# A change to a kernel

A Trainium2 kernel in raw Bass. Each change is traced through the code before it is run; then its result is given, and at the end why.

## The inputs

From the reference program:

~~~python
D_MODEL = 1024
BATCH = 1
SEQ = 256
DEPTH = 2
MEM_LEN = 256
HEAD_DIM = 64
N_SELF_HEADS = 12
N_KV_HEADS_SWA = 3
N_CROSS_HEADS = 4
SWA_WINDOW = 128
BLOCK = 128
ROPE_THETA = 10000.0
D_FF = 3584
N_EXPERTS = 8
TOP_K = 2
RMS_EPS = 1e-6
N_MIXERS = 2
MAX_START = 4096
SELF_W = N_SELF_HEADS * HEAD_DIM
KV_W_SWA = N_KV_HEADS_SWA * HEAD_DIM
CROSS_W = N_CROSS_HEADS * HEAD_DIM
IN_W_SWA = SELF_W + 2 * KV_W_SWA + CROSS_W
IN_W_SB = 3 * SELF_W + CROSS_W
MIX_W = SELF_W + CROSS_W
kernel_name = "hybrid_swa_stickbreak_memx_moe"
_drawn_inputs = setup_inputs
def setup_inputs(seed: int = 0) -> dict:
    key = jax.random.key(seed)
    ks = jax.random.split(key, 32)
    f32 = jnp.float32
    def nrm(k, shape, fan_in):
        return jax.random.normal(k, shape, f32) * (fan_in ** -0.5)
    def gain(k):
        return 1.0 + 0.05 * jax.random.normal(k, (D_MODEL,), f32)
    x = jax.random.normal(ks[0], (BATCH, SEQ, D_MODEL), f32)
    mem = jax.random.normal(ks[1], (BATCH, MEM_LEN, D_MODEL), f32)
    start = jax.random.randint(ks[2], (BATCH, 1), 0, MAX_START, dtype=jnp.int32)
    positions = start + jnp.arange(SEQ, dtype=jnp.int32)[None, :]
    return {
        "x": x,
        "mem": mem,
        "positions": positions,
        "l0_attn_pre_g": gain(ks[3]),
        "l0_mem_g": gain(ks[4]),
        "l0_w_in": nrm(ks[5], (D_MODEL, IN_W_SWA), D_MODEL),
        "l0_w_mem_kv": nrm(ks[6], (D_MODEL, 2 * CROSS_W), D_MODEL),
        "l0_sinks": 0.5 * jax.random.normal(ks[7], (N_SELF_HEADS,), f32),
        "l0_w_out": nrm(ks[8], (MIX_W, D_MODEL), MIX_W),
        "l0_attn_post_g": gain(ks[9]),
        "l0_ffn_pre_g": gain(ks[10]),
        "l0_w_gate": nrm(ks[11], (D_MODEL, D_FF), D_MODEL),
        "l0_w_up": nrm(ks[12], (D_MODEL, D_FF), D_MODEL),
        "l0_w_down": nrm(ks[13], (D_FF, D_MODEL), D_FF),
        "l0_ffn_post_g": gain(ks[14]),
        "l1_attn_pre_g": gain(ks[15]),
        "l1_mem_g": gain(ks[16]),
        "l1_w_in": nrm(ks[17], (D_MODEL, IN_W_SB), D_MODEL),
        "l1_w_mem_kv": nrm(ks[18], (D_MODEL, 2 * CROSS_W), D_MODEL),
        "l1_w_out": nrm(ks[19], (MIX_W, D_MODEL), MIX_W),
        "l1_attn_post_g": gain(ks[20]),
        "l1_ffn_pre_g": gain(ks[21]),
        "l1_w_router": nrm(ks[22], (D_MODEL, N_EXPERTS), D_MODEL),
        "l1_w_gate": nrm(ks[23], (N_EXPERTS, D_MODEL, D_FF), D_MODEL),
        "l1_w_up": nrm(ks[24], (N_EXPERTS, D_MODEL, D_FF), D_MODEL),
        "l1_w_down": nrm(ks[25], (N_EXPERTS, D_FF, D_MODEL), D_FF),
        "l1_ffn_post_g": gain(ks[26]),
    }
def setup_inputs(seed=0):
    import zlib
    import numpy as np
    out = dict(_drawn_inputs(seed))
    spreads = {}
    factors = {'l1_mem_g': 8.0}
    for name, (base, spread) in spreads.items():
        noise = np.random.default_rng([zlib.crc32(name.encode()), seed]).standard_normal(out[name].shape)
        drawn = base * np.exp(spread * noise) if base else spread * noise
        out[name] = __import__('jax').numpy.asarray(drawn.astype(out[name].dtype))
    for name, factor in factors.items():
        out[name] = (out[name] * factor).astype(out[name].dtype)
    return out
~~~

## The kernel

This version passes the check below. Parts that the changes do not touch are left out, as marked.

~~~python
from contextlib import ExitStack
import concourse.bass as bass
from concourse import mybir
P = 128
D = 1024
KD = D // P
S = 256
NT = S // P
HD = 64
NH = 12
NKV = 3
NC = 4
GQ = NH // NKV
MEM = 256
FF = 3584
FB = 512
NB = FF // FB
CB = FB // P
# ... lines 19 to 27 left out
PW = KD * FB // 2
RAW = 6
CUT = 3
NPC = 6 * NB
# ... lines 32 to 43 left out
TP2 = 0.0019350051879882812
TP3 = TWO_PI - TP1 - TP2
ROUND = 12582912.0
ALU = mybir.AluOpType
ACT = mybir.ActivationFunctionType
AX = mybir.AxisListType
F32 = mybir.dt.float32
F32R = mybir.dt.float32r
BF16 = mybir.dt.bfloat16
I32 = mybir.dt.int32
U32 = mybir.dt.uint32
NORMS = ["l0_mem_g", "l0_attn_pre_g", "l0_attn_post_g", "l0_ffn_pre_g", "l1_mem_g", "l0_ffn_post_g",
         "l1_attn_pre_g", "l1_attn_post_g", "l1_ffn_pre_g", "l1_ffn_post_g"]
MEM0, PRE0, POST0, FPRE0, MEM1, FPOST0, PRE1, POST1, FPRE1, FPOST1 = range(len(NORMS))
NORM_ORDER = [(MEM0, 0), (MEM0, 1), (PRE0, 0), (PRE0, 1), (POST0, 0), (FPRE0, 0), (POST0, 1), (FPRE0, 1),
              (MEM1, 0), (MEM1, 1), (FPOST0, 0), (PRE1, 0), (FPOST0, 1), (PRE1, 1),
              (POST1, 0), (FPRE1, 0), (POST1, 1), (FPRE1, 1), (FPOST1, 0), (FPOST1, 1)]
NORM_COUNT = {x: n + 1 for n, x in enumerate(NORM_ORDER)}
NG = 2
PAIRS = (4, 5, 0, 1, 2, 3)
PAIR_COUNT = {p: n + 1 for n, p in enumerate(PAIRS)}
PAIR_BEFORE = {p: PAIRS[n - 2] for n, p in enumerate(PAIRS) if n >= 2}
MIX1 = (6, 4)
STORES = (((0, D),), ((0, D // 2), (D // 2, D)))
TURN = (1, 1, 4, 4, 4, 4, 0, 7)
USED_TURN = 27
class Banks:
    def __init__(self, filled, drained):
        self.filled, self.drained = filled, drained
        self.count = [0] * len(filled)
        self.at = {}
    def fill(self, label, bank, j=0):
        n = self.count[bank]
        self.count[bank] += 1
        self.at[label] = (bank, n + 1)
        return self.drained[bank], n + j * TURN[bank]
    def full(self, label, j=0):
        bank, n = self.at[label]
        return self.filled[bank], n + j * TURN[bank]
    def empty(self, label, j=0):
        bank, n = self.at[label]
        return self.drained[bank], n + j * TURN[bank]
    def full_sem(self, label):
        return self.filled[self.at[label][0]]
    def empty_sem(self, label):
        return self.drained[self.at[label][0]]
def trunk(nc, t):
    with ExitStack() as ctx:
        def sb(name, shape, dt=F32):
            return ctx.enter_context(nc.sbuf_tensor(name, shape, dt))
        def sem(name):
            return ctx.enter_context(nc.semaphore(name))
# ... lines 96 to 98 left out
        x_hi = sb("x_hi", [P, KD, S], F32R)
        x_lo = sb("x_lo", [P, KD, S], F32R)
        h_hi = sb("h_hi", [P, 2, FB], F32R)
        h_lo = sb("h_lo", [P, 2, FB], F32R)
# ... lines 103 to 107 left out
        mixT = sb("mixT", [P, KD, S])
# ... lines 109 to 119 left out
        before = work[:, P:2 * P]
# ... lines 121 to 138 left out
        wr = sb("wr", [P, KD, NE])
# ... lines 140 to 170 left out
        psum = ctx.enter_context(nc.psum_tensor("psum", [P, 8, 512], F32))
        memT = reg_a[:, :].rearrange("p (k s) -> p k s", k=KD)
        xT = reg_b[:, :].rearrange("p (k s) -> p k s", k=KD)
# ... lines 174 to 186 left out
        qcT = mixT[:, 6:8, :]
        kdup = mixT[:, 0:3, :].rearrange("p k s -> p (k s)").rearrange("p (t g u c) -> p t g u c", t=NT, g=NKV, u=2)
# ... lines 189 to 194 left out
        row_parts = [x[0:1, :, :].rearrange("p u c -> p (u c)") for x in (h_hi, h_lo)]
# ... lines 196 to 207 left out
        rows = mixT[:, :, :].rearrange("p (t a) s -> p t (a s)", t=NT)
# ... lines 209 to 220 left out
        def bank(b, lo=0, hi=512):
            return psum[:, b, lo:hi]
# ... lines 223 to 227 left out
        used = sem("used")
# ... lines 229 to 258 left out
        def cols(w, lo, hi):
            w = w.rearrange("(k p) n -> p k n", p=P)
            return [w[:, 4 * half:4 * half + 4, lo:hi] for half in range(2)]
        def down_rows(w, b):
            w = w[b * FB:(b + 1) * FB, :].rearrange("(p c) n -> p c n", c=CB)
            return [w[:, 2 * half:2 * half + 2, :] for half in range(2)]
        pieces = []
        for b in range(NB + 1):
            pieces += [(kind, b, half) for kind in "gu" for half in range(2) if b < NB]
            pieces += [("d", b - 1, half) for half in range(2) if b >= 1]
        place = {x: n for n, x in enumerate(pieces)}
# ... lines 270 to 275 left out
        for lo, hi in IN0:
            loads += cols(t["l0_w_in"], lo, hi)
        for lo in (0, 512):
            loads += cols(t["l0_w_out"], lo, lo + 512)
        FFN0 = len(loads)
        for kind, b, half in pieces:
            if kind == "d":
                loads.append(down_rows(t["l0_w_down"], b)[half])
            else:
                loads.append(cols(t["l0_w_gate" if kind == "g" else "l0_w_up"], b * FB, (b + 1) * FB)[half])
# ... lines 286 to 291 left out
        loads += [cols(t["l1_w_out"], lo, lo + 512)[half] for half in range(2) for lo in (0, 512)]
# ... lines 293 to 304 left out
        def cut0_parts(i):
            lo, hi = CUT0_COLS[i]
            return [x[:, CUT0_SLOT[i], lo:hi] for x in (w_hi, w_lo)]
        def cut0_raw(i):
            lo, hi = CUT0_COLS[i]
            return raw[:, (2 + i) % RAW, 0:hi - lo]
        def cut1_load(i):
            return FFN0 + NPC + 2 + min(i, CUT1 - 2)
        def cut1_cols(i):
            h = PW // 2
            return {CUT1 - 2: slice(0, h), CUT1 - 1: slice(h, PW)}.get(i, slice(0, PW))
        def cut1_parts(i):
            return [x[:, CUT1_SLOT[i], cut1_cols(i)] for x in (w_hi, w_lo)]
        def mix1(k, cs):
            if k < 4:
                return x_hi[:, k, cs], x_lo[:, k, cs]
            r = slice((k - 4) % 2 * S + (cs.start or 0), (k - 4) % 2 * S + (cs.stop or S))
            return h_hi[:, (k - 4) // 2, r], h_lo[:, (k - 4) // 2, r]
# ... lines 323 to 326 left out
        def _(pe):
            n_raw = [0]
            class Block:
                def __init__(self, w=FB, halves=range(2)):
# ... lines 331 to 337 left out
                def at(self, k, lo, hi):
                    return raw_at(self.n + k // 4, 4, self.w)[:, k % 4, lo:hi]
# ... lines 340 to 345 left out
            def end(ins, label):
                ins.then_inc(bk.full_sem(label), 1)
            def turn(norm, tag, banks, tiles=range(NT), src=xn):
                for tt in tiles:
                    pe.wait_ge(scaled, NORM_COUNT[norm, tt])
                    for hf in range(2):
# ... lines 352 to 357 left out
                        end(ins, label)
# ... lines 359 to 363 left out
            def memory_kv(layer, srcT, banks):
# ... lines 365 to 367 left out
                for half in range(2):
                    w.landed(half)
                    for tt in range(NT):
                        pe.wait_ge(*bk.empty(("mem0T", tt, half)))
                    ks = range(4 * half, 4 * half + 4)
                    for c in range(2):
                        for k in ks:
                            ins = pe.matmul(bank(banks[0], c * S, (c + 1) * S), w.at(k, c * P, (c + 1) * P),
                                            srcT[:, k, :], start=(c == 0 and k == 0),
                                            stop=(k == KD - 1), skip_group_check=True)
                    if half == 1:
                        end(ins, ("kmT", layer))
                    for tt in range(NT):
                        for k in ks:
                            ins = pe.matmul(bank(banks[1], tt * 256, (tt + 1) * 256),
                                            srcT[:, k, tt * P:(tt + 1) * P], w.at(k, 256, 512),
                                            start=(tt == 0 and k == 0), stop=(k == KD - 1),
                                            skip_group_check=True)
                    if half == 0:
                        turn(PRE0, "x0T", (0, 1, 2, 3))
                end(ins, ("vm", layer))
                w.done(("vm", layer))
            def thrice(out, x, w, first, last):
                pe.matmul(out, x[0], w[0], start=first, stop=False, skip_group_check=True)
                pe.matmul(out, x[0], w[1], start=False, stop=False, skip_group_check=True)
                return pe.matmul(out, x[1], w[0], start=False, stop=last, skip_group_check=True)
            n_used = [0]
            def wait_cut0(i):
                pe.wait_ge(lo_ok, i + 1)
            def in_block(tag, banks, i, half):
                wait_cut0(i + half)
                w = [y.rearrange("p (c n) -> p c n", c=4) for y in cut0_parts(i + half)]
                for tt in range(NT):
                    label = ("in", tag, tt)
                    if half == 0:
                        begin(label, banks[tt])
                    for c in range(4):
                        k = 4 * half + c
                        ins = thrice(bank(banks[tt], 0, 384), [y[:, k, tt * P:(tt + 1) * P] for y in (x_hi, x_lo)],
                                     [y[:, c, :] for y in w], k == 0, k == KD - 1)
                    if half == 1:
                        end(ins, label)
                if half == 0:
                    ins.then_inc(used, 1)
                    n_used[0] += 1
                    cut0_free[i] = (used, n_used[0])
                else:
                    cut0_free[i + 1] = bk.full(("in", tag, NT - 1))
            def memory_queries(c):
                if c == 0:
                    begin(("qcT", 0), 7)
                for k in range(KD):
# ... lines 420 to 422 left out
                    ins = thrice(bank(7, c * S, (c + 1) * S), w, [y[:, k, :] for y in (x_hi, x_lo)],
                                 c == 0 and k == 0, k == KD - 1)
                if c == 1:
                    end(ins, ("qcT", 0))
                    cut0_free[6] = cut0_free[7] = bk.full(("qcT", 0))
            def turn_queries(tag, tt, b):
# ... lines 429 to 433 left out
                end(ins, label)
            def turn_keys(tt, b):
# ... lines 436 to 440 left out
                end(ins, ("kT", tt))
            def scores(u, layer, i, tt, q, k, keys):
                lo, hi = keys
                masked = layer == 0 and i < NKV
                K = hi - lo
                for b in range(2):
                    begin(("s", u, b), 2 * (u % 2) + b)
                    if masked:
                        pe.matmul(bank(2 * (u % 2) + b, 0, 2 * K).rearrange("p (h k) -> p h k", h=2), ident_b[:, :],
                                  band_b[:, 2 * P - K:2 * P].unsqueeze(1).to_broadcast((P, 2, K)),
                                  start=True, stop=False, skip_group_check=True)
                for s2 in range(2):
                    for b in range(2):
                        r = slice(HD * b, HD * b + HD)
                        kc = k[r, i if layer == 0 and i < NKV else s2, lo:hi]
                        qc = q[r, (2 * i if i < NKV else 0) + s2, tt * P:(tt + 1) * P]
                        ins = pe.matmul(bank(2 * (u % 2) + b, s2 * K, (s2 + 1) * K), qc, kc,
                                        start=not masked, stop=True, skip_group_check=True)
                        if s2 == 1:
                            end(ins, ("s", u, b))
            def turn_probs(u, nk):
                pe.wait_ge(norm_ok, u + 1)
                for b in range(2):
# ... lines 464 to 468 left out
                    end(ins, ("pT", u, b))
            def weigh(u, i, nk, val, kt0, bb=None):
                bb = 6 + u % 2 if bb is None else bb
                begin(("o", u), bb)
                for b in range(2):
                    pe.wait_ge(*bk.empty(("pT", u, b)))
                for s2 in range(2):
                    for b in range(2):
                        h = (0 if i < NKV else 2 * s2 + b) * HD + (i * HD if i < NKV else 0)
                        for kt in range(nk):
                            ins = pe.matmul(psum[HD * b:HD * b + HD, bb, s2 * P:(s2 + 1) * P],
                                            val[:, kt0 + kt, h:h + HD], probsT(u)[:, b, s2, kt, :],
                                            start=(kt == 0), stop=(kt == nk - 1), skip_group_check=True)
                end(ins, ("o", u))
            def weigh_unit(unit):
                u, i, keys, val, kt0 = (unit[x] for x in (0, 2, 6, 7, 8))
                weigh(u, i, (keys[1] - keys[0]) // P, val, kt0)
            def turn_unit(unit):
                u, keys = unit[0], unit[6]
                turn_probs(u, (keys[1] - keys[0]) // P)
            def mix_part(layer, tt, w, ks, b):
                for hf in w:
                    label = ("mix", layer, tt, hf)
                    if ks[0] == 0:
                        begin(label, b + hf)
                    for k in ks:
                        ins = pe.matmul(bank(b + hf), mixT[:, k, tt * P:(tt + 1) * P], w[hf].at(k, 0, FB),
                                        start=(k == 0), stop=(k == KD - 1))
                    if ks[-1] == KD - 1:
                        end(ins, label)
                        if tt == NT - 1:
                            w[hf].done(label)
            pe.wait_ge(ones_ok, 1)
            pe.wait_ge(gain_row_in[MEM0], 16)
            for hf in range(2):
                begin(("gain", MEM0, hf), 6 + hf)
                ins = pe.matmul(bank(6 + hf), ones[0:1, :], gains[0:1, MEM0, hf * 512:(hf + 1) * 512],
                                start=True, stop=True)
                end(ins, ("gain", MEM0, hf))
            pe.wait_ge(row_hi, 2)
            pe.wait_ge(row_lo, 1)
            for hf in range(2):
                begin(("gain", PRE0, hf), 4 + hf)
                for n, x in enumerate(row_parts):
                    ins = pe.matmul(bank(4 + hf), ones_r, x[:, hf * 512:(hf + 1) * 512],
                                    start=(n == 0), stop=(n == 1), skip_group_check=True)
                end(ins, ("gain", PRE0, hf))
            pe.wait_ge(ident_ok, 1)
            turn(MEM0, "mem0T", (0, 1, 2, 3))
            memory_kv(0, memT, (6, 7))
            turned("x0T")
# ... lines 520 to 556 left out
            head_k, memory_k = range(2 * NKV), range(2 * NKV, KD)
# ... lines 558 to 571 left out
            mix_part(0, 1, {1: w[1]}, range(KD - 1), 2)
            turn(FPRE0, "f0T", (4, 5, 6, 7), [0])
            mix_part(0, 1, {1: w[1]}, [KD - 1], 2)
            rot = [0]
            def gate_up(kind, b, tt, halves=range(2), cs=range(4)):
# ... lines 577 to 580 left out
                for half in halves:
# ... lines 582 to 584 left out
                    for c in cs:
                        k = 4 * half + c
                        x = [y[:, k, tt * P:(tt + 1) * P] for y in (x_hi, x_lo)]
                        ins = thrice(bank(bk.at[label][0]), x, [y[:, c, :] for y in w], k == 0, k == KD - 1)
                    if half == 0 and tt == NT - 1:
                        ins.then_inc(used, 1)
                        n_used[0] += 1
                        cut_free[m] = (used, n_used[0])
                if 1 in halves:
                    end(ins, label)
                    if tt == NT - 1:
                        cut_free[m] = bk.full(label)
            def turn_hidden(b, tt):
                pe.wait_ge(*bk.empty(("u0", b, tt)))
                begin(("h0T", b, tt), 7)
                for c in range(CB):
                    ins = pe.transpose(bank(7, c * P, (c + 1) * P), hid0[:, b % 2, tt, c * P:(c + 1) * P],
                                       ident[:, :])
                end(ins, ("h0T", b, tt))
            def down(b, tt):
                if b == 0:
                    for hf in range(2):
                        begin(("y0", tt, hf), 2 * tt + hf)
                pe.wait_ge(*bk.empty(("h0T", b, tt)))
                for half in range(2):
                    m = place["d", b, half]
                    pe.wait_ge(lo_ok, CUT0 + m + 1)
                    w = cut_at(m, "d")
                    for hf in range(2):
                        for c in range(2):
                            cc = 2 * half + c
                            h = [y[:, tt, cc * P:(cc + 1) * P] for y in (h_hi, h_lo)]
                            ins = thrice(bank(2 * tt + hf), h, [y[:, c, hf * 512:(hf + 1) * 512] for y in w],
                                         b == 0 and cc == 0, b == NB - 1 and cc == CB - 1)
                        if b == NB - 1 and half == 1:
                            end(ins, ("y0", tt, hf))
                    if tt == NT - 1:
                        if b == NB - 1 and half == 1:
                            cut_free[m] = bk.full(("y0", tt, 1))
                        else:
                            ins.then_inc(used, 1)
                            n_used[0] += 1
                            cut_free[m] = (used, n_used[0])
            for b in range(NB):
                if b == 0:
                    for half in range(2):
                        pe.wait_ge(*bk.empty(("f0T", 0, half)))
                        gate_up("g", b, 0, [half])
                    gate_up("u", b, 0, [0], (0, 1))
                    turn(FPRE0, "f0T", (4, 5, 6, 7), [1])
                    gate_up("u", b, 0, [0], (2, 3))
                    for half in range(2):
                        pe.wait_ge(*bk.empty(("f0T", 1, half)))
                        gate_up("g", b, 1, [half])
                    gate_up("u", b, 1, [0])
                    gate_up("u", b, 0, [1])
                    gate_up("u", b, 1, [1])
                    continue
                gate_up("g", b, 0)
                turn_hidden(b - 1, 0)
                gate_up("g", b, 1)
                turn_hidden(b - 1, 1)
                gate_up("u", b, 0)
                gate_up("u", b, 1)
                if b >= 1:
                    down(b - 1, 0)
                    if b == NB - 1:
                        turn_hidden(b, 0)
                    down(b - 1, 1)
            turn_hidden(NB - 1, 1)
            turn(MEM1, "mem1T", (4, 5, 6, 4), src=memb)
            down(NB - 1, 0)
            down(NB - 1, 1)
# ... lines 658 to 661 left out
            for c in range(2):
                for k in range(KD):
                    ins = pe.matmul(bank(4, c * S, (c + 1) * S), w.at(k, c * P, (c + 1) * P), memT[:, k, :],
                                    start=(k == 0), stop=(k == KD - 1))
            end(ins, ("kmT", 1))
            turn(PRE1, "x1T", (0, 1, 2, 3), [0])
            begin(("vm", 1), 5)
            for tt in range(NT):
                if tt == 1:
                    turn(PRE1, "x1T", (0, 1, 2, 3), [1])
                for k in range(KD):
                    ins = pe.matmul(bank(5, tt * 256, (tt + 1) * 256), memT[:, k, tt * P:(tt + 1) * P],
                                    w.at(k, 256, 512), start=(k == 0), stop=(k == KD - 1))
            end(ins, ("vm", 1))
# ... lines 676 to 679 left out
            def rows3(label, b, tt, i, lo, hi):
                begin(label, b)
                for k in range(KD):
                    if k % 4 == 0:
                        wait_cut1(i + k // 4)
                    w = [y[:, k % 4, lo:hi] for y in cut1_at(i + k // 4, 4)]
                    x = [y[:, k, tt * P:(tt + 1) * P] for y in (x_hi, x_lo)]
                    ins = thrice(bank(b, 0, hi - lo), x, w, k == 0, k == KD - 1)
                end(ins, label)
            def cols3(label, b, i, los, split):
                begin(label, b)
                for n, lo in enumerate(los):
                    for k in range(KD):
# ... lines 693 to 695 left out
                        w = [y[:, c, lo:lo + P] for y in cut1_at(m, split)]
                        ins = thrice(bank(b, n * S, (n + 1) * S), w, [y[:, k, :] for y in (x_hi, x_lo)],
                                     k == 0, k == KD - 1)
                end(ins, label)
            HEAD_CUT = {("q", 2): 2, ("k", 2): 3, ("q", 0): 6, ("k", 0): 7, ("q", 1): 8, ("k", 1): 9}
            def head_cols_in(kind, g, b):
                i = HEAD_CUT[kind, g]
                cols3((kind, g), b, i, (0, 128), KD)
                cut1_free[i] = bk.full((kind, g))
            def stick_scores(p):
                for b in range(2):
                    bb = 2 * (p % 2) + b
                    begin(("z", p, b), bb)
                    r = slice(HD * b, HD * b + HD)
                    pe.matmul(bank(bb, 0, 256), kT[r, p, 0:P], qT[r, p, :], start=True, stop=False,
                              skip_group_check=True)
                    ins = pe.matmul(bank(bb, 256, 384), kT[r, p, P:2 * P], qT[r, p, P:2 * P], start=False,
                                    stop=False, skip_group_check=True)
                    end(ins, ("z", p, b))
            def stick_sum(p):
                pe.wait_ge(soft_b, PAIR_COUNT[p])
                for b in range(2):
                    bb = 2 * (p % 2) + b
                    begin(("zc", p, b), bb)
                    pe.matmul(bank(bb, 0, 256), upper_neg[:, :], soft[:, p % 2, b, 0:256], start=False,
                              stop=False, skip_group_check=True)
                    pe.matmul(bank(bb, P, 2 * P), ones_neg[:, :], soft[:, p % 2, b, 256:384], start=False,
                              stop=False, skip_group_check=True)
                    ins = pe.matmul(bank(bb, 256, 384), upper_neg[:, :], soft[:, p % 2, b, 256:384],
                                    start=False, stop=True, skip_group_check=True)
                    end(ins, ("zc", p, b))
            def stick_weigh(p, bb):
                pe.wait_ge(stick_b, PAIR_COUNT[p])
                begin(("os", p), bb)
                for b in range(2):
                    h = (2 * p + b) * HD
                    o = psum[HD * b:HD * b + HD, bb, :]
                    pe.matmul(o[:, 0:256], v[:, 0, h:h + HD], stick[:, p % 2, b, 0:256], start=True,
                              stop=False, skip_group_check=True)
                    ins = pe.matmul(o[:, P:2 * P], v[:, 1, h:h + HD], stick[:, p % 2, b, 256:384],
                                    start=False, stop=True, skip_group_check=True)
                end(ins, ("os", p))
# ... lines 738 to 779 left out
            def mix_part1(tt, hf, ks):
# ... lines 781 to 783 left out
                for k in ks:
# ... lines 785 to 790 left out
                    ins = thrice(bank(MIX1[tt] + hf), mix1(k, slice(tt * P, (tt + 1) * P)),
# ... lines 792 to 794 left out
            def mix_late(tt):
                for k in (2, 3):
                    drained_all(("os", k))
                    for hf in range(2):
                        ins = mix_part1(tt, hf, (k,))
                        if k == 3:
                            end(ins, ("mix", 1, tt, hf))
# ... lines 802 to 807 left out
            ins.then_inc(used, 1)
            n_used[0] += 1
            cut1_free[12] = (used, n_used[0])
# ... lines 811 to 819 left out
            ins.then_inc(used, 1)
            n_used[0] += 1
            cut1_free[13] = (used, n_used[0])
# ... lines 823 to 826 left out
            def keep_running(n):
                pe.wait_ge(drained[1], bk.count[1])
                for _ in range(n):
                    pe.matmul(bank(1), h_hi[:, 0, 0:P], h_hi[:, 1, :],
                              start=True, stop=True, skip_group_check=True)
# ... lines 832 to 834 left out
            for tt in range(NT):
# ... lines 836 to 838 left out
                for k in range(KD):
                    ins = pe.matmul(bank(0, tt * NE, (tt + 1) * NE), xT[:, k, tt * P:(tt + 1) * P],
                                    wr[:, k, :], start=(k == 0), stop=(k == KD - 1))
                if tt == 0:
                    keep_running(3)
            end(ins, ("logits",))
# ... lines 845 to 852 left out
            end(ins, ("rank",))
            def gather(labels, waits):
                for hf in range(2):
                    s, n = waits[hf]
                    pe.wait_ge(s, n)
                    for c in range(4):
                        k = 4 * hf + c
                        for tt in range(NT):
                            ins = pe.matmul(bank(4 + hf, c * P, (c + 1) * P), rows[:, tt, k * P:(k + 1) * P],
                                            pick[:, tt, :], start=(tt == 0), stop=(tt == NT - 1))
                    end(ins, labels[hf])
# ... lines 864 to 872 left out
            def expert_job(j, last):
# ... lines 874 to 878 left out
                def use(ins, m):
                    ins.then_inc(used, 1)
                    n_used[0] += 1
                    job_free[m] = n_used[0]
# ... lines 883 to 885 left out
                def expert_rows(kind, b):
# ... lines 887 to 889 left out
                    for half in range(2):
# ... lines 891 to 894 left out
                        for c in range(4):
                            k = 4 * half + c
                            ins = thrice(bank(bb), (picked_hi[:, k, :], picked_lo[:, k, :]),
                                         [y[:, c, :] for y in w], k == 0, k == KD - 1)
                        if half == 0:
                            use(ins, m)
                    end(ins, label)
                    job_free[m] = label
                def expert_turn(b):
                    jbegin(("T", b), 7)
                    pe.wait_ge(*bk.empty(("u", b), j))
                    for c in range(CB):
                        ins = pe.transpose(bank(7, c * P, (c + 1) * P), hid1[:, b % 2, c * P:(c + 1) * P],
                                           ident[:, :])
                    end(ins, ("T", b))
                def expert_down(b, half):
                    if b == 0 and half == 0:
                        for hf in range(2):
                            jbegin(("y", hf), hf)
                    if half == 0:
                        pe.wait_ge(*bk.empty(("T", b), j))
                    m = place["d", b, half]
                    w = jcut(m, "d")
                    for hf in range(2):
                        for c in range(2):
                            cc = 2 * half + c
                            h = [y[:, b % 2, cc * P:(cc + 1) * P] for y in (h_hi, h_lo)]
                            ins = thrice(bank(hf), h, [y[:, c, hf * 512:(hf + 1) * 512] for y in w],
                                         b == 0 and cc == 0, b == NB - 1 and cc == CB - 1)
                        if b == NB - 1 and half == 1:
                            end(ins, ("y", hf))
                    if b == NB - 1 and half == 1:
                        job_free[m] = ("y", 1)
                    else:
                        use(ins, m)
                def next_rows():
                    pe.wait_ge(rows_in, 16 * j + 16)
                    for hf in range(2):
                        jbegin(("gather", hf), 4 + hf)
                        for c in range(4):
                            k = 4 * hf + c
                            ins = pe.transpose(bank(4 + hf, c * P, (c + 1) * P), x_rows[:, k * P:(k + 1) * P],
                                               ident[:, :])
                        end(ins, ("gather", hf))
                for b in range(NB):
                    expert_rows("g", b)
                    if last and b == 0:
                        pe.wait_ge(pick_last_ok, 1)
                        begin(("pickT",), 6)
                        for tt in range(NT):
                            ins = pe.transpose(bank(6, tt * P, (tt + 1) * P), pick_last[:, tt, :], ident[:, :])
                        end(ins, ("pickT",))
                    if b >= 1:
                        expert_turn(b - 1)
                    expert_rows("u", b)
                    if b >= 1:
                        expert_down(b - 1, 0)
                        if b == NB - 1:
                            expert_turn(b)
                            if not last:
                                next_rows()
                        expert_down(b - 1, 1)
                expert_down(NB - 1, 0)
                expert_down(NB - 1, 1)
                if not last:
                    return
                pe.wait_ge(*bk.empty(("pickT",)))
                def others(tt, first):
                    pe.wait_ge(whole_lo, tt + 1)
                    for hf in range(2):
                        b = 2 + 2 * tt + hf
                        if first:
                            jbegin(("back", tt, hf), b)
                        for n, x in enumerate(whole_parts):
                            ins = pe.matmul(bank(b), ident_r, x[:, tt, hf * 512:(hf + 1) * 512],
                                            start=(first and n == 0), stop=(not first and n == 1),
                                            skip_group_check=True)
                        if not first:
                            end(ins, ("back", tt, hf))
                def own(tt, first):
                    for hf in range(2):
                        b, cs = 2 + 2 * tt + hf, slice(hf * 512, (hf + 1) * 512)
                        if first:
                            jbegin(("back", tt, hf), b)
                        pe.wait_ge(y_hi_ok, hf + 1)
                        pe.matmul(bank(b), pickT[:, tt, :], y_parts[0][:, cs],
                                  start=first, stop=False, skip_group_check=True)
                        pe.wait_ge(*bk.empty(("y", hf), j))
                        ins = pe.matmul(bank(b), pickT[:, tt, :], y_parts[1][:, cs],
                                        start=False, stop=not first, skip_group_check=True)
                        if not first:
                            end(ins, ("back", tt, hf))
# ... lines 987 to 998 left out
        def _(act):
# ... lines 1000 to 1010 left out
            def drain_turned(tag, dst, tiles=range(NT)):
                for tt in tiles:
                    label = (tag, tt, 0)
                    copy(label, dst[:, 0:4, tt * P:(tt + 1) * P],
                         bank(bk.at[label][0]).rearrange("p (c s) -> p c s", c=4))
# ... lines 1016 to 1033 left out
            def mixed(u, i, tt):
                copy(("o", u), mixT[:, 2 * i:2 * i + 2, tt * P:(tt + 1) * P],
                     bank(bk.at["o", u][0], 0, 256).rearrange("p (c s) -> p c s", c=2))
# ... lines 1037 to 1072 left out
            def raise_turned(tag, tt):
                for hf in range(2):
                    label = (tag, tt, hf)
                    raise_part(label, x_hi[:, 4 * hf:4 * hf + 4, tt * P:(tt + 1) * P],
                               bank(bk.at[label][0]).rearrange("p (c s) -> p c s", c=4))
# ... lines 1078 to 1105 left out
            def queries_in(tag, tt):
                label = ("qT", tag, tt)
                c0 = 0 if tag == "a" else 3
                copy(label, qT[:, c0:c0 + 3, tt * P:(tt + 1) * P],
                     bank(bk.at[label][0], 0, 384).rearrange("p (c s) -> p c s", c=3))
            for i in range(CUT, 6):
                cut_high_in(i)
            for tt in range(NT):
                copy(("kT", tt), kT[:, 0:NKV, tt * P:(tt + 1) * P],
                     bank(bk.at["kT", tt][0], 0, NKV * P).rearrange("p (c s) -> p c s", c=NKV))
# ... lines 1116 to 1120 left out
            def post_norm(norm, tt, labels, out):
                for hf in range(2):
                    act.wait_ge(*bk.full(labels + (tt, hf)))
                at = bk.at[labels + (tt, 0)][0]
                square_sum(norm, tt, out[:, tt, :], psum[:, at:at + 2, :].rearrange("p a b -> p (a b)"))
# ... lines 1126 to 1138 left out
            for i, (kind, b, half) in enumerate(pieces):
                tt = half
                if kind == "g":
# ... lines 1142 to 1145 left out
                    act.activation(act0[:, tt, :], bank(bk.at[label][0]), ACT.Silu)\
                        .then_inc(bk.empty_sem(label), 1)
                if (kind == "g" and b >= 1) or (kind, b) == ("d", NB - 2):
                    hb = b - 1 if kind == "g" else NB - 1
                    raise_part(("h0T", hb, tt), h_hi[:, tt, :], bank(7))
                if (kind, b, half) == ("d", NB - 1, 0):
# ... lines 1152 to 1161 left out
            post_norm(FPOST0, 0, ("y0",), xn)
            pre_norm(PRE1, 0, 2)
            post_norm(FPOST0, 1, ("y0",), xn)
# ... lines 1165 to 1173 left out
            def log_terms(*pairs):
                for p in pairs:
# ... lines 1176 to 1179 left out
                    ins = act.activation(soft[:, p % 2, :, :], psum[:, 2 * (p % 2):2 * (p % 2) + 2, 0:384], ACT.Abs)
# ... lines 1181 to 1193 left out
            def stick_out(p):
                raise_part(("os", p), mix1(p, slice(0, S))[0], bank(bk.at["os", p][0], 0, 256))
            def mixed1(u, i, tt):
                raise_part(("o", u), h_hi[:, 1, :].rearrange("p (c s) -> p c s", c=2)[:, :, tt * P:(tt + 1) * P],
                           bank(bk.at["o", u][0], 0, 256).rearrange("p (c s) -> p c s", c=2))
# ... lines 1199 to 1237 left out
            def cut_high1(j, m):
# ... lines 1239 to 1241 left out
                else:
                    last = job_free[i]
                    free = bk.full(last, j) if isinstance(last, tuple) else (used, last + USED_TURN * j)
                cut_high(m, m, (16 * NPC // RAW) * j + 16 * (PRE // RAW + m // RAW + 1), free)
            def drain_rows(tt):
                for hf in range(2):
                    label = ("f1T", tt, hf)
                    copy(label, xT[:, 4 * hf:4 * hf + 4, tt * P:(tt + 1) * P],
                         bank(bk.at[label][0]).rearrange("p (c s) -> p c s", c=4))
# ... lines 1251 to 1258 left out
            for tt in range(NT):
                act.wait_ge(rstd_ok, NORM_COUNT[FPRE1, tt])
                act.activation(rows[:, tt, :], xn[:, tt, :], ACT.Copy, scale=rstd[:, FPRE1, tt:tt + 1])\
# ... lines 1262 to 1275 left out
            def expert_job(j, last):
                def full(label):
                    act.wait_ge(*bk.full(label, j))
                for i, (kind, b, half) in enumerate(pieces):
                    if (kind, half) == ("g", 1):
                        full(("g", b))
                        act.activation(act1[:, b % 2, :], bank(bk.at["g", b][0]), ACT.Silu)\
                            .then_inc(bk.empty_sem(("g", b)), 1)
                        if b >= 1:
                            raise_part(("T", b - 1), h_hi[:, (b - 1) % 2, :], bank(7), j)
                    if (kind, b, half) == ("d", NB - 2, 0):
                        raise_part(("T", NB - 1), h_hi[:, (NB - 1) % 2, :], bank(7), j)
                    if last and (kind, b, half) == ("d", 0, 0):
# ... lines 1289 to 1292 left out
                    if (kind, b, half) == ("d", NB - 2, 1) and not last:
                        for hf in range(2):
                            gathered(("gather", hf), hf, j)
                    if last and i == NPC - 2:
                        act.wait_ge(used, job_free[last_free] + USED_TURN * j)
                        others_high(0)
                    if last and i == NPC - 1:
# ... lines 1300 to 1311 left out
                    if not last or i + CUT < NPC:
# ... lines 1313 to 1316 left out
            for tt in range(NT):
                for hf in range(2):
                    act.wait_ge(*bk.full(("back", tt, hf), n_jobs - 1))
                square_sum(FPOST1, tt, spare[:, tt, :],
                           psum[:, 2 + 2 * tt:4 + 2 * tt, :].rearrange("p a b -> p (a b)"))
        @block.vector
        def _(dve):
# ... lines 1324 to 1345 left out
            def drain_turned(tag, dst, tiles=range(NT)):
                for tt in tiles:
                    label = (tag, tt, 1)
                    copy(label, dst[:, 4:8, tt * P:(tt + 1) * P],
                         bank(bk.at[label][0]).rearrange("p (c s) -> p c s", c=4))
# ... lines 1351 to 1356 left out
            def post_norm(norm, tt, labels, out):
                at = bk.at[labels + (tt, 0)][0]
                gain_here(norm, tt)
                dve.wait_ge(summed, NORM_COUNT[norm, tt])
                add_normed(norm, tt, out, psum[:, at:at + 2, :].rearrange("p a b -> p (a b)"))
# ... lines 1362 to 1365 left out
            def row_max(u, layer, i, tt, nk):
# ... lines 1367 to 1369 left out
                src = psum[:, 2 * (u % 2):2 * (u % 2) + 2, 0:2 * K].rearrange("p b (h k) -> p b h k", h=2)
# ... lines 1371 to 1414 left out
            def lower_turned(tag, tt):
                for hf in range(2):
                    label = (tag, tt, hf)
                    part = (slice(None), slice(4 * hf, 4 * hf + 4), slice(tt * P, (tt + 1) * P))
                    lower_part(label, x_lo[part], bank(bk.at[label][0]).rearrange("p (c s) -> p c s", c=4),
                               x_hi[part])
            def cut_rest_in(i):
                dve.wait_ge(hi_ok, i + 1)
                hi, lo = cut0_parts(i)
                dve.tensor_tensor(lo, cut0_raw(i), hi.bitcast(F32), ALU.subtract).then_inc(lo_ok, 1)
            def scale_first(norm, src):
                b = bk.at["gain", norm, 0][0]
                for hf in range(2):
                    dve.wait_ge(*bk.full(("gain", norm, hf)))
                for tt in range(NT):
                    inverse_rms(norm, tt)
                    dve.scalar_tensor_tensor(out=xn[:, tt, :], in0=src[:, tt, :], scalar=rstd[:, norm, tt:tt + 1],
                                             in1=psum[:, b:b + 2, :].rearrange("p a b -> p (a b)"), op0=ALU.mult,
# ... lines 1433 to 1469 left out
            for n, (tag, tt) in enumerate(ROPE):
                label = ("in", tag, tt)
                nh = NKV if tag == "k" else 6
                bb = bk.at[label][0]
# ... lines 1474 to 1515 left out
            for i, (kind, b, half) in enumerate(pieces):
                tt = half
                if (kind == "g" and b >= 1) or (kind, b) == ("d", NB - 2):
                    hb = b - 1 if kind == "g" else NB - 1
                    lower_part(("h0T", hb, tt), h_lo[:, tt, :], bank(7), h_hi[:, tt, :])
                if (kind, b, half) == ("d", NB - 1, 0):
                    drain_turned("mem1T", memT)
                if kind == "u":
# ... lines 1524 to 1526 left out
                    dve.tensor_tensor(hid0[:, b % 2, tt, :].rearrange("p (c q) -> p q c", c=CB),
                                      act0[:, tt, :].rearrange("p (q c) -> p q c", c=CB),
                                      bank(bk.at[label][0]).rearrange("p (q c) -> p q c", c=CB),
# ... lines 1530 to 1532 left out
            temp = mixT[:, :, :].rearrange("p (t a) s -> p t (a s)", t=NT)
            def cut_rest1st(i):
                n = cut1_load(i)
                dve.wait_ge(hi_ok, BASE1 + i + 1)
                hi, lo = cut1_parts(i)
                dve.tensor_tensor(lo, raw[:, n % RAW, cut1_cols(i)], hi.bitcast(F32), ALU.subtract).then_inc(lo_ok, 1)
            cut_rest1st(0)
            post_norm(FPOST0, 0, ("y0",), temp)
            pre_norm(PRE1, 0, hres)
            post_norm(FPOST0, 1, ("y0",), temp)
# ... lines 1543 to 1568 left out
            def mix_low(u, tt):
                part = [x[:, 1, :].rearrange("p (c s) -> p c s", c=2)[:, :, tt * P:(tt + 1) * P]
                        for x in (h_hi, h_lo)]
                lower_part(("o", u), part[1], bank(bk.at["o", u][0], 0, 256).rearrange("p (c s) -> p c s", c=2),
                           part[0])
            def stick_low(p):
                hi, lo = mix1(p, slice(0, S))
                lower_part(("os", p), lo, bank(bk.at["os", p][0], 0, 256), hi)
# ... lines 1577 to 1672 left out
            def gathered(label, hf, j=None):
                part = (slice(None), slice(4 * hf, 4 * hf + 4), slice(None))
# ... lines 1675 to 1699 left out
            def expert_job(j, last):
                def full(label):
                    dve.wait_ge(*bk.full(label, j))
                for i, (kind, b, half) in enumerate(pieces):
                    if (kind, half) == ("g", 1) and b >= 1:
                        lower_part(("T", b - 1), h_lo[:, (b - 1) % 2, :], bank(7), h_hi[:, (b - 1) % 2, :], j)
                    if (kind, half) == ("u", 1):
                        dve.wait_ge(*bk.empty(("g", b), j))
                        full(("u", b))
                        dve.tensor_tensor(hid1[:, b % 2, :].rearrange("p (c q) -> p q c", c=CB),
                                          act1[:, b % 2, :].rearrange("p (q c) -> p q c", c=CB),
                                          bank(bk.at["u", b][0]).rearrange("p (q c) -> p q c", c=CB),
                                          ALU.mult).then_inc(bk.empty_sem(("u", b)), 1)
                    if (kind, b, half) == ("d", NB - 2, 0):
                        lower_part(("T", NB - 1), h_lo[:, (NB - 1) % 2, :], bank(7), h_hi[:, (NB - 1) % 2, :], j)
                    if (kind, b, half) == ("d", NB - 2, 1) and not last:
                        for hf in range(2):
                            gathered(("gather", hf), hf, j)
                    if last and i == NPC - 2:
                        others_low(0)
                    if last and i == NPC - 1:
                        dve.wait_ge(gate_ok, 1)
                        for hf in range(2):
                            cs = slice(hf * 512, (hf + 1) * 512)
# ... lines 1724 to 1735 left out
                    if not last or i + CUT < NPC:
# ... lines 1737 to 1742 left out
            for tt in range(NT):
                dve.wait_ge(summed, NORM_COUNT[FPOST1, tt])
                dve.tensor_tensor(part1[:, tt, :], psum[:, 2 + 2 * tt:4 + 2 * tt, :].rearrange("p a b -> p (a b)"),
# ... lines 1746 to 1748 left out
                for lo, hi in STORES[tt]:
                    dve.scalar_tensor_tensor(out=hres[:, tt, lo:hi], in0=part1[:, tt, lo:hi],
                                             scalar=rstd[:, FPOST1, tt:tt + 1], in1=hres[:, tt, lo:hi],
                                             op0=ALU.mult, op1=ALU.add).then_inc(added, 1)
        @block.gpsimd
        def _(pool):
# ... lines 1755 to 1762 left out
            def where(m, lo, cmp, fill, step, ch):
                x = m[:, lo:lo + P]
# ... lines 1765 to 1865 left out
            for norm, tt in NORM_ORDER:
# ... lines 1867 to 1877 left out
                if (norm, tt) == (FPRE1, NT - 1):
                    for u in range(NT):
                        pool.wait_ge(rows_ok, u + 1)
                        pool.dma_start(xs[u * P:(u + 1) * P, :], rows[:, u, :]).then_inc(rows_out, 16)
# ... lines 1882 to 1884 left out
        def _(sp):
# ... lines 1886 to 1900 left out
            for n, src in enumerate(loads[:2]):
# ... lines 1902 to 1904 left out
            for n, src in enumerate(loads[2:RAW], 2):
# ... lines 1906 to 1911 left out
            for n, src in enumerate(loads[RAW:], RAW):
# ... lines 1913 to 1916 left out
            def expert_load(e, m, free):
# ... lines 1918 to 1921 left out
                if kind == "d":
                    w = t["l1_w_down"][bass.ds(e, 1), b * FB:(b + 1) * FB, :]
                    src = w.rearrange("e (p c) n -> p (e c) n", c=CB)[:, 2 * half:2 * half + 2, :]
                else:
                    w = t["l1_w_gate" if kind == "g" else "l1_w_up"]
                    src = w[bass.ds(e, 1), 4 * half * P:4 * (half + 1) * P, b * FB:(b + 1) * FB]\
# ... lines 1928 to 1951 left out
            for tt in range(NT):
                for lo, hi in STORES[tt]:
                    n_stored += 1
                    sp.wait_ge(added, 6 + n_stored)
                    sp.dma_start(t["out"][0, tt * P:(tt + 1) * P, lo:hi], hres[:, tt, lo:hi]).then_inc(stored, 16)
# ... lines 1957 to 1975 left out
~~~

## The check

Each version is built for the chip and then run in the instruction-level simulator with its race detector on. The run must end, and the outputs must be finite and agree with the reference within bounds. A version can fail by a data race, a semaphore race, a deadlock, NaN or inf, wrong values, a read of memory that it has not written, or a refusal by the build. The simulator fills memory that was never written with NaN and refuses most reads of bytes that still belong to an earlier tile. The race detector takes semaphore waits and drains, with what follows from them, as order. Queue order serves between TensorE's matmuls and transposes, except in the row-tile case below; on another engine it does not order a compute instruction's write after an earlier compute instruction's read, whatever the distance. It also counts as data races, when nothing orders them, two engines on one PSUM bank and 32-partition quadrant, reads included; two matmuls from different row tiles of one tiling mode into one bank and quadrant; and two Pool instructions in which different Q7 cores both read or both write the same 16 partitions, the cores being counted from each operand's start partition. A wait on an engine's compute instruction covers its earlier compute instructions. Most reads of SBUF or PSUM bytes last written under another tensor's name are refused, padding included.

## Change 1, to the kernel above

~~~diff
--- before.py
+++ after.py
@@ -391,6 +391,16 @@
                 pe.matmul(out, x[0], w[0], start=first, stop=False, skip_group_check=True)
                 pe.matmul(out, x[0], w[1], start=False, stop=False, skip_group_check=True)
                 return pe.matmul(out, x[1], w[0], start=False, stop=last, skip_group_check=True)
+            def thrice_rows(outs, x, ws, first, last):
+                ends = [None, None]
+                upper, lower = slice(0, P // 2), slice(P // 2, P)
+                for turn_no, order in enumerate(((upper, lower), (lower, upper))):
+                    for n, (i, j) in enumerate(((0, 0), (0, 1), (1, 0))):
+                        for m, (out, w, rows) in enumerate(zip(outs, ws, order)):
+                            ends[m] = pe.matmul(out, x[i][rows, :], w[j][rows, :],
+                                                start=first and turn_no == 0 and n == 0,
+                                                stop=last and turn_no == 1 and n == 2, skip_group_check=True)
+                return ends
             n_used = [0]
             def wait_cut0(i):
                 pe.wait_ge(lo_ok, i + 1)
@@ -610,19 +620,20 @@
                     m = place["d", b, half]
                     pe.wait_ge(lo_ok, CUT0 + m + 1)
                     w = cut_at(m, "d")
-                    for hf in range(2):
-                        for c in range(2):
-                            cc = 2 * half + c
-                            h = [y[:, tt, cc * P:(cc + 1) * P] for y in (h_hi, h_lo)]
-                            ins = thrice(bank(2 * tt + hf), h, [y[:, c, hf * 512:(hf + 1) * 512] for y in w],
-                                         b == 0 and cc == 0, b == NB - 1 and cc == CB - 1)
-                        if b == NB - 1 and half == 1:
-                            end(ins, ("y0", tt, hf))
+                    for c in range(2):
+                        cc = 2 * half + c
+                        h = [y[:, tt, cc * P:(cc + 1) * P] for y in (h_hi, h_lo)]
+                        ends = thrice_rows([bank(2 * tt + hf) for hf in range(2)], h,
+                                           [[y[:, c, hf * 512:(hf + 1) * 512] for y in w] for hf in range(2)],
+                                           b == 0 and cc == 0, b == NB - 1 and cc == CB - 1)
+                    if b == NB - 1 and half == 1:
+                        for hf in range(2):
+                            end(ends[hf], ("y0", tt, hf))
                     if tt == NT - 1:
                         if b == NB - 1 and half == 1:
                             cut_free[m] = bk.full(("y0", tt, 1))
                         else:
-                            ins.then_inc(used, 1)
+                            ends[1].then_inc(used, 1)
                             n_used[0] += 1
                             cut_free[m] = (used, n_used[0])
             for b in range(NB):
@@ -915,18 +926,18 @@
                         pe.wait_ge(*bk.empty(("T", b), j))
                     m = place["d", b, half]
                     w = jcut(m, "d")
-                    for hf in range(2):
-                        for c in range(2):
-                            cc = 2 * half + c
-                            h = [y[:, b % 2, cc * P:(cc + 1) * P] for y in (h_hi, h_lo)]
-                            ins = thrice(bank(hf), h, [y[:, c, hf * 512:(hf + 1) * 512] for y in w],
-                                         b == 0 and cc == 0, b == NB - 1 and cc == CB - 1)
-                        if b == NB - 1 and half == 1:
-                            end(ins, ("y", hf))
+                    for c in range(2):
+                        cc = 2 * half + c
+                        h = [y[:, b % 2, cc * P:(cc + 1) * P] for y in (h_hi, h_lo)]
+                        ends = thrice_rows([bank(hf) for hf in range(2)], h,
+                                           [[y[:, c, hf * 512:(hf + 1) * 512] for y in w] for hf in range(2)],
+                                           b == 0 and cc == 0, b == NB - 1 and cc == CB - 1)
                     if b == NB - 1 and half == 1:
+                        for hf in range(2):
+                            end(ends[hf], ("y", hf))
                         job_free[m] = ("y", 1)
                     else:
-                        use(ins, m)
+                        use(ends[1], m)
                 def next_rows():
                     pe.wait_ge(rows_in, 16 * j + 16)
                     for hf in range(2):
~~~

### Trace

1. The diff in order.
   - Hunk 1 adds `thrice_rows(outs, x, ws, first, last)` on TensorE. It has six (turn, n) combinations over two outputs, so 12 matmuls of 64 contraction rows each. It returns the last matmul per output.
   - Hunk 2 rewrites the body of `down(b, tt)`. It touches banks `2*tt` and `2*tt+1`, operands `h_hi`/`h_lo` and `cut_at(m, "d")`, the full semaphores of `("y0", tt, hf)`, and `used`.
   - Hunk 3 rewrites `expert_down(b, half)`. It touches banks 0 and 1, operands `h_hi`/`h_lo` and `jcut(m, "d")`, the full semaphores of `("y", hf)`, and `used` through `use(ends[1], m)`.

2. Shapes. `h` holds two views `y[:, tt, cc*P:(cc+1)*P]`, each [128, 128], and `ws[hf]` holds two views of [128, 512]. With `rows` = 0:64 or 64:128, the stationary operand is [64, 128], the moving operand [64, 512] and the output [128, 512] fp32. The output is 2 KiB per partition, exactly one bank. Both operands of each matmul start at the same partition, 0 or 64, which the Trainium skill's TensorE page lists as legal row tile positions. The kernel already takes 64-row operands in `scores` (`r = slice(HD * b, HD * b + HD)`). No build refusal is visible here.

3. Is the arithmetic whole? For out 0, turn 0 uses `upper` for hi·hi, hi·lo and lo·hi, and turn 1 uses `lower` for the same three. Out 1 does lower first, then upper. Both halves of the 128 contraction rows are therefore summed once per term, the same products as `thrice`.

4. Flags. In `down`, `first` is true for b=0, cc=0, so `start` is set only at turn 0, n=0, once per bank. For b=0, c=1 (cc=1), `first` is false and the matmuls accumulate. A middle trip, b=3, has neither flag. `last` is true for b=6, cc=3 (NB=7, CB=4), and `stop` is set at turn 1, n=2 for each output. Out 0's `start` clears bank `2*tt` and out 1's clears bank `2*tt+1`; neither touches the other. No partial sum is cleared late.

5. Semaphore counts in `down`. The old code put one increment of `used` on the last matmul when `tt == NT-1`, except for b=6, half=1. The new code puts one on `ends[1]` under the same branches. `ends[1]` is the m=1 matmul of turn 1, n=2 in trip c=1, the last one issued for the piece. For b=6, half=1, each `("y0", tt, hf)` gets one increment, as before. The total is unchanged.

6. Semaphore counts in `expert_down`. There are 7 blocks × 2 halves, with `use` called on all but the last, so 13. Together with `expert_rows`, which calls `use` once per kind and block (2 × 7 = 14), this makes 27, equal to `USED_TURN = 27`. The end of `("y", 0)` now comes after trip c=1 of both outputs, one matmul before that of `("y", 1)`. That is later than before, but nothing between them waits on it, so no cycle is added.

7. Do the reads of the weight piece finish before its slot is freed? `ends[1]` is the last issued, and a wait on an engine's compute instruction covers its earlier compute instructions. This closes for `cut_free[m]` and `job_free[m]`.

8. Which physical tiles of the array write which bank? Take `down(0, 0)`, half=0, c=0, outs = banks 0 and 1. The order issued is:
   - turn 0, three times: bank 0 from rows 0:64 (row tile at 0), then bank 1 from rows 64:128 (row tile at 64);
   - turn 1, three times: bank 0 from rows 64:128, then bank 1 from rows 0:64.

   During a single turn the two streams use different banks. The question is the seam between the turns.

9. At the seam, matmul 5 (turn 0, n=2, m=0) writes bank 0 from the row tile at 0. Matmul 6 writes bank 1 from the row tile at 64. Matmul 7 (turn 1, n=0, m=0) writes bank 0 from the row tile at 64. Matmuls 5 and 7 have the same 64-row tiling mode, the same bank, all 128 partitions and so all four quadrants, but different row tiles. Does anything order them? Between them stands only matmul 6. The text of `thrice_rows` contains no `wait_ge` and no `then_inc`. Queue order does not serve across row tiles.

10. Could matmul 6 order the pair indirectly? It shares row tile 64 with matmul 7, so it precedes 7, but 5 and 6 lie in different row tiles, and that link rests on queue order again. A path would need a semaphore wait, and TensorE waits on nothing here. The Trainium skill's PSUM page states that different row tiles may not access one bank at the same time, that software must synchronise them, and that two such writes into one bank and quadrant raised the collision error when measured. These are 512-column matmuls, far above the four columns given for the error.

11. The bank 1 seam is the same: matmul 6 from row tile 64 against matmul 8 from row tile 0. A further seam lies between trips: c=0 ends bank 0 on `lower`, and c=1 begins bank 0 on `upper`, with no wait between. The half=0 to half=1 step has `pe.wait_ge(lo_ok, CUT0 + m + 1)`, but that waits for the weight split on another engine, not for the previous matmul.

12. Does an existing use share this pattern harmlessly? In `scores` and `stick_scores` the two 64-row groups go to `2 * (u % 2) + b` or `2 * (p % 2) + b`, a separate bank per row tile, so that code never mixes row tiles in an open bank. The masked matmul and `stick_sum` use all 128 rows, a different tiling mode. The new code differs exactly in switching row tile within one bank.

13. `expert_down` repeats the seam on banks 0 and 1 for every piece of every job, but `down(0, 0)` is reached earlier in the TensorE program.

14. Weighing: sums, flags, counts and slot release all hold. The unordered pair on bank 0 in the first `thrice_rows` call is present on every schedule, since no semaphore lies between the two matmuls. The forecast is a data race of the PSUM bank kind between two row tiles, first met in `down(0, 0)`.

Verdict before the run: it fails with a data race (chance of passing: 4 in 100).

### Result

The version failed with a data race.

~~~text
PsumBankConflict: PSUM bank conflict (core 0): PE WRITE(psum) and the earlier PE WRITE(psum) both use PSUM bank 0, partitions 0-31, and nothing orders them: the earlier instruction is PE instruction #681 and engine PE is only synchronized with PE instructions through #628. PSUM collision: two Tensor Engine matmuls from different row tiles (stationary operands at SBUF partitions 0 and 64, tiling mode 64x128) write the same PSUM bank quadrant (partitions 0-127 and 0-127) without ordering. The PE array runs different row tiles of one tiling mode concurrently; on trn2 this is NRT error 1004 (PSUM_COLLISION) at 4 or more fp32 columns per matmul and silently wrong sums at 1-2 columns.
Prior Instruction I-933 :  PE Matmult out=[dt.float32@psum_set:[[4096, 128], [1, 512]]] in=[dt.float32r@w_hi_set+4096:[[6144, 64], [1, 512]], dt.float32r@h_lo_set:[[1024, 64], [1, 128]]] start_tensor_calc=False stop_tensor_calc=False tile_size=(64, 128) tile_position=(0, 0) 
Current Instruction I-935 :  PE Matmult out=[dt.float32@psum_set:[[4096, 128], [1, 512]]] in=[dt.float32r@w_hi_set+397312:[[6144, 64], [1, 512]], dt.float32r@h_hi_set+65536:[[1024, 64], [1, 128]]] start_tensor_calc=False stop_tensor_calc=False tile_size=(64, 128) tile_position=(64, 0) 
~~~

## Trying a fix

Step 9 found this fault: I-933 (`h_lo`, row tile 0, #681) is its matmul 5 and I-935 (`h_hi`, row tile 64) its matmul 7, both in bank 0, with PE synchronized only through #628. Step 11's seams need the same order.

~~~diff
--- before.py
+++ after.py
@@ -227,4 +227,5 @@
         lo_ok = sem("lo_ok")
         used = sem("used")
+        seam = sem("seam")
         part_hi = sem("part_hi")
         x_in, mem_in = [[sem(f"{name}{tt}_in") for tt in range(NT)] for name in ("x", "mem")]
@@ -392,8 +393,8 @@
                 pe.matmul(out, x[0], w[1], start=False, stop=False, skip_group_check=True)
                 return pe.matmul(out, x[1], w[0], start=False, stop=last, skip_group_check=True)
-            def thrice_rows(outs, x, ws, first, last):
+            def thrice_rows(c, seam_no, outs, x, ws, first, last):
                 ends = [None, None]
                 upper, lower = slice(0, P // 2), slice(P // 2, P)
-                for turn_no, order in enumerate(((upper, lower), (lower, upper))):
+                for turn_no, order in enumerate(((upper, lower), (lower, upper))[::1 - 2 * c]):
                     for n, (i, j) in enumerate(((0, 0), (0, 1), (1, 0))):
                         for m, (out, w, rows) in enumerate(zip(outs, ws, order)):
@@ -401,4 +402,7 @@
                                                 start=first and turn_no == 0 and n == 0,
                                                 stop=last and turn_no == 1 and n == 2, skip_group_check=True)
+                    if turn_no == 0:
+                        ends[1].then_inc(seam, 1)
+                        pe.wait_ge(seam, seam_no)
                 return ends
             n_used = [0]
@@ -624,5 +628,6 @@
                         cc = 2 * half + c
                         h = [y[:, tt, cc * P:(cc + 1) * P] for y in (h_hi, h_lo)]
-                        ends = thrice_rows([bank(2 * tt + hf) for hf in range(2)], h,
+                        ends = thrice_rows(c, CB * (NT * b + tt) + cc + 1,
+                                           [bank(2 * tt + hf) for hf in range(2)], h,
                                            [[y[:, c, hf * 512:(hf + 1) * 512] for y in w] for hf in range(2)],
                                            b == 0 and cc == 0, b == NB - 1 and cc == CB - 1)
@@ -930,5 +935,6 @@
                         cc = 2 * half + c
                         h = [y[:, b % 2, cc * P:(cc + 1) * P] for y in (h_hi, h_lo)]
-                        ends = thrice_rows([bank(hf) for hf in range(2)], h,
+                        ends = thrice_rows(c, CB * NB * j + (CB * (NB * NT + b) + cc + 1),
+                                           [bank(hf) for hf in range(2)], h,
                                            [[y[:, c, hf * 512:(hf + 1) * 512] for y in w] for hf in range(2)],
                                            b == 0 and cc == 0, b == NB - 1 and cc == CB - 1)
~~~

Matmul 6 raises `seam`, and its wait covers matmul 5, so matmuls 7 and 8 follow both. Reversing the order for `c == 1` keeps each bank's row tile across trips and pieces, so those seams vanish. `down` raises `seam` 56 times, each job 28 times; the closed-form counts match. The risks are one more semaphore and a count that relies on `j` numbering the jobs from zero, as `rows_in` suggests. A pass is likely. Chance of passing: 85 in 100.

The patched version passed the check.

The pass confirms that the `seam` waits, with the reversed order for `c == 1`, leave no reported conflict in `down` or `expert_down`; neither part was tested alone, and the patched version was not run on a chip. The lines that call `expert_job` and number `j` are left out, so the counts per job rest on the pass. The patch cures the fault and keeps the split into row tiles. It gives up overlap at each mid-trip switch, where TensorE waits once. Both callers use the mended helper, and the printed code shows no further place.

## Why change 1 failed

Two TensorE writes from different row tiles of one tiling mode may not meet in one PSUM bank and quadrant without order; the check and the Trainium skill's PSUM page state this. Before the change, `thrice` used all 128 contraction rows, so `down` and `expert_down` made no row-tile switch and queue order served.

A run on a chip may meet this fault: the same page reports measured error 1004 at four or more fp32 columns, and these matmuls have 512. This kernel on a chip: not run.

The trace in hindsight. Steps 9 and 10 decided it.

Step 6 is false in "now comes after trip c=1 of both outputs": `ends[0]` is the 11th of that trip's 12 matmuls, and bank 1's last follows it, as the same sentence then concedes. The verdict does not rest on this.

The result settles the doubt in step 10: matmul 6 by itself gives no order between 5 and 7. In the patched version it does, because it raises `seam` and TensorE waits for that count. The seams of step 11 and the `expert_down` copy of step 13 were not reported, but follow from the same loop. The patched version orders the switch inside each trip and removes the one between trips. The counts of steps 5 and 6 (13 + 14 = 27) recount correctly, and the patch leaves the increments of `used` as they were.

To carry over. When a change splits the contraction rows of a TensorE matmul, list for each PSUM bank and 32-partition quadrant the row tiles that write it in turn, and look at every switch between row tiles of the same tiling mode for a semaphore wait or a drain that covers the earlier write.
